# Moving the scaled receptance and key products of the pair loop from VectorE to GpSimd, with the spill order and semaphores that go with it

A Trainium2 kernel in raw Bass, reviewed for correctness before it was run.

## The reference

~~~python
import jax, jax.numpy as jnp
from jax import lax
import numpy as np
D_MODEL = 1024
BATCH = 1
SEQ = 512
DEPTH = 1
GRID_W = 64
CTX_LEN = 256
D_CONV = 512
CONV_W = 3
D_RWKV = 512
HEAD_SIZE = 64
N_RWKV_HEADS = D_RWKV // HEAD_SIZE
D_MIX = D_CONV + D_RWKV
D_DECAY_LORA = 64
D_AAA_LORA = 64
D_GATE_LORA = 128
COL_SIZES = (D_CONV, D_CONV, D_CONV, D_RWKV, D_RWKV, D_RWKV, D_GATE_LORA, D_DECAY_LORA, D_DECAY_LORA, D_AAA_LORA, D_AAA_LORA)
COL_SPLITS = (512, 1024, 1536, 2048, 2560, 3072, 3200, 3264, 3328, 3392)
D_IN_PROJ = 3 * D_CONV + 3 * D_RWKV + D_GATE_LORA + 2 * D_DECAY_LORA + 2 * D_AAA_LORA
N_KEYS = 128
N_EXPERTS = N_KEYS * N_KEYS
PEER_HEADS = 8
PEER_TOPK = 16
D_QUERY = 256
D_HALF = D_QUERY // 2
PEER_CHUNK = 128
NORM_EPS = 1e-6
LNX_EPS = 64e-5
kernel_name = 'hybrid_conv_rwkv7_peer_dit_layer'
def _rmsnorm(x, g):
    xf = x.astype(jnp.float32)
    xf = xf * lax.rsqrt(jnp.mean(xf * xf, axis=-1, keepdims=True) + NORM_EPS)
    return xf.astype(x.dtype) * g
def _modulate(h, shift, scale):
    return h * (1 + scale) + shift
def _neighbours(z):
    pad = [(0, 0)] * (z.ndim - 2) + [(1, 1), (0, 0)]
    zp = jnp.pad(z, pad)
    return zp[..., :-2, :], zp[..., 2:, :]
def _conv3(z, w):
    prev, nxt = _neighbours(z)
    return w[0] * prev + w[1] * z + w[2] * nxt
def _token_shift(z, mu_prev, mu_next):
    prev, nxt = _neighbours(z)
    return z + mu_prev * (prev - z) + mu_next * (nxt - z)
def _wkv_scan(s0, r, w, k, v, kk, a, reverse):
    xs = tuple(jnp.moveaxis(z, 1, 0) for z in (r, w, k, v, kk, a))
    def step(s, inp):
        r_t, w_t, k_t, v_t, kk_t, a_t = inp
        sa = jnp.einsum('bhvk,bhk->bhv', s, kk_t)
        s = (s * w_t[:, :, None, :]
             - sa[..., :, None] * (kk_t * a_t)[:, :, None, :]
             + v_t[..., :, None] * k_t[:, :, None, :])
        return s, jnp.einsum('bhvk,bhk->bhv', s, r_t)
    s_fin, ys = lax.scan(step, s0, xs, reverse=reverse)
    return s_fin, jnp.moveaxis(ys, 0, 1)
def _token_mixer(h, s0_fwd, s0_bwd, on_grid, with_output, w_in, w_out, conv_w, tshift_mu,
                 decay_w0, decay_w2, iclr_a0, iclr_a2, gate_w2, k_k, k_a, r_k, lnx_g, lnx_b):
    bsz, length, _ = h.shape
    (xb, xc_gate, xc, r, k, v, g_lo, wf_lo, wb_lo, af_lo, ab_lo) = jnp.split(h @ w_in, COL_SPLITS, axis=-1)
    def heads(z):
        return z.astype(jnp.float32).reshape(bsz, length, N_RWKV_HEADS, HEAD_SIZE)
    r = _token_shift(r, tshift_mu[0, 0], tshift_mu[1, 0])
    k = _token_shift(k, tshift_mu[0, 1], tshift_mu[1, 1])
    v = _token_shift(v, tshift_mu[0, 2], tshift_mu[1, 2])
    r_h, k_h, v_h = heads(r), heads(k), heads(v)
    kk = k_h * k_k.astype(jnp.float32).reshape(N_RWKV_HEADS, HEAD_SIZE)
    kk = kk * lax.rsqrt(jnp.sum(kk * kk, axis=-1, keepdims=True) + 1e-12)
    k_a_h = k_a.astype(jnp.float32).reshape(N_RWKV_HEADS, HEAD_SIZE)
    finals, outs = [], []
    for d, (lo_w, lo_a, s0) in enumerate(((wf_lo, af_lo, s0_fwd), (wb_lo, ab_lo, s0_bwd))):
        logw = -jax.nn.softplus(-(decay_w0[d] + jnp.tanh(lo_w) @ decay_w2[d]).astype(jnp.float32)) - 0.5
        decay = heads(jnp.exp(-jnp.exp(logw)))
        a = heads(jax.nn.sigmoid(iclr_a0[d] + lo_a @ iclr_a2[d]))
        k_d = k_h * (1 + (a - 1) * k_a_h)
        s_fin, y_d = _wkv_scan(s0, r_h, decay, k_d, v_h, kk, a, reverse=(d == 1))
        finals.append(s_fin)
        outs.append(y_d)
    if not with_output:
        return None, finals[0], finals[1]
    y = outs[0] + outs[1]
    mu = jnp.mean(y, axis=-1, keepdims=True)
    var = jnp.mean(jnp.square(y - mu), axis=-1, keepdims=True)
    y = ((y - mu) * lax.rsqrt(var + LNX_EPS)).reshape(bsz, length, D_RWKV) * lnx_g + lnx_b
    bonus = jnp.sum(r_h * k_h * r_k.astype(jnp.float32), axis=-1, keepdims=True) * v_h
    y = (y + bonus.reshape(bsz, length, D_RWKV)).astype(h.dtype)
    y_rwkv = y * (jax.nn.sigmoid(g_lo) @ gate_w2)
    z = xc_gate * xc
    if on_grid:
        rows = length // GRID_W
        z = _conv3(z.reshape(bsz, rows, GRID_W, D_CONV), conv_w).reshape(bsz, length, D_CONV)
    else:
        z = _conv3(z, conv_w)
    y_conv = xb * z
    out = jnp.concatenate([y_conv, y_rwkv], axis=-1) @ w_out
    return out, finals[0], finals[1]
def _peer(h, wq, subkeys, u, v):
    bsz, length, dim = h.shape
    chunks = h.reshape(-1, PEER_CHUNK, dim)
    def chunk_fn(hc):
        q = (hc @ wq).reshape(PEER_CHUNK, PEER_HEADS, 2, D_HALF)
        s = jnp.einsum('chsd,hskd->chsk', q, subkeys)
        vals, idx = lax.top_k(s, PEER_TOPK)
        cand = vals[:, :, 0, :, None] + vals[:, :, 1, None, :]
        cand_idx = idx[:, :, 0, :, None] * N_KEYS + idx[:, :, 1, None, :]
        sc, pos = lax.top_k(cand.reshape(PEER_CHUNK, PEER_HEADS, PEER_TOPK * PEER_TOPK), PEER_TOPK)
        ex = jnp.take_along_axis(cand_idx.reshape(PEER_CHUNK, PEER_HEADS, PEER_TOPK * PEER_TOPK), pos, axis=-1)
        g = jax.nn.softmax(sc.astype(jnp.float32), axis=-1).astype(hc.dtype)
        act = jax.nn.gelu(jnp.einsum('chkd,cd->chk', u[ex], hc), approximate=False)
        return jnp.einsum('chk,chkd->cd', g * act, v[ex])
    return lax.map(chunk_fn, chunks).reshape(bsz, length, dim)
def setup_inputs(seed: int = 0) -> dict:
    key = jax.random.key(seed)
    ks = jax.random.split(key, 25)
    L, D = DEPTH, D_MODEL
    def nrm(k, shape, s):
        return jax.random.normal(k, shape, jnp.float32) * s
    return {
        'x': nrm(ks[0], (BATCH, SEQ, D), 1.0),
        'c': nrm(ks[1], (BATCH, D), 1.0),
        'ctx': nrm(ks[2], (BATCH, CTX_LEN, D), 1.0),
        'c_ctx': nrm(ks[3], (D,), 1.0),
        'w_mod': nrm(ks[4], (L, D, 6 * D), 0.5 * D ** -0.5),
        'b_mod': nrm(ks[5], (L, 6 * D), 0.01),
        'norm_gains': 1.0 + nrm(ks[6], (L, 4, D), 0.05),
        'w_in': nrm(ks[7], (L, D, D_IN_PROJ), D ** -0.5),
        'w_out': nrm(ks[8], (L, D_MIX, D), D_MIX ** -0.5),
        'conv_w': nrm(ks[9], (L, CONV_W, D_CONV), CONV_W ** -0.5),
        'tshift_mu': jax.random.uniform(ks[10], (L, 2, 3, D_RWKV), jnp.float32, 0.0, 0.5),
        'decay_w0': jax.random.uniform(ks[11], (L, 2, D_RWKV), jnp.float32, -6.0, 0.0),
        'decay_w2': nrm(ks[12], (L, 2, D_DECAY_LORA, D_RWKV), 0.5 * D_DECAY_LORA ** -0.5),
        'iclr_a0': nrm(ks[13], (L, 2, D_RWKV), 0.5),
        'iclr_a2': nrm(ks[14], (L, 2, D_AAA_LORA, D_RWKV), 0.5 * D_AAA_LORA ** -0.5),
        'gate_w2': nrm(ks[15], (L, D_GATE_LORA, D_RWKV), D_GATE_LORA ** -0.5),
        'k_k': 0.85 + nrm(ks[16], (L, D_RWKV), 0.05),
        'k_a': 1.0 + nrm(ks[17], (L, D_RWKV), 0.05),
        'r_k': nrm(ks[18], (L, N_RWKV_HEADS, HEAD_SIZE), 0.1),
        'lnx_g': 1.0 + nrm(ks[19], (L, D_RWKV), 0.05),
        'lnx_b': nrm(ks[20], (L, D_RWKV), 0.01),
        'peer_wq': nrm(ks[21], (L, D, PEER_HEADS * D_QUERY), D ** -0.5),
        'peer_subkeys': nrm(ks[22], (L, PEER_HEADS, 2, N_KEYS, D_HALF), D_HALF ** -0.5),
        'peer_u': nrm(ks[23], (L, N_EXPERTS, D), D ** -0.5),
        'peer_v': nrm(ks[24], (L, N_EXPERTS, D), D ** -0.5),
    }
def reference(x, c, ctx, c_ctx, w_mod, b_mod, norm_gains, w_in, w_out, conv_w, tshift_mu,
              decay_w0, decay_w2, iclr_a0, iclr_a2, gate_w2, k_k, k_a, r_k, lnx_g, lnx_b,
              peer_wq, peer_subkeys, peer_u, peer_v):
    bsz = x.shape[0]
    s_zero = jnp.zeros((bsz, N_RWKV_HEADS, HEAD_SIZE, HEAD_SIZE), jnp.float32)
    for l in range(DEPTH):
        last = l == DEPTH - 1
        mp = dict(w_in=w_in[l], w_out=w_out[l], conv_w=conv_w[l], tshift_mu=tshift_mu[l],
                  decay_w0=decay_w0[l], decay_w2=decay_w2[l], iclr_a0=iclr_a0[l], iclr_a2=iclr_a2[l],
                  gate_w2=gate_w2[l], k_k=k_k[l], k_a=k_a[l], r_k=r_k[l], lnx_g=lnx_g[l], lnx_b=lnx_b[l])
        ng = norm_gains[l]
        mod_lat = (jax.nn.silu(c) @ w_mod[l] + b_mod[l])[:, None, :]
        sh1, sc1, gt1, sh2, sc2, gt2 = jnp.split(mod_lat, 6, axis=-1)
        mod_ctx = jax.nn.silu(c_ctx) @ w_mod[l] + b_mod[l]
        csh1, csc1, cgt1, csh2, csc2, cgt2 = jnp.split(mod_ctx, 6, axis=-1)
        hc = _modulate(_rmsnorm(ctx, ng[0]), csh1, csc1)
        yc, st_fwd, st_bwd = _token_mixer(hc, s_zero, s_zero, False, not last, **mp)
        hx = _modulate(_rmsnorm(x, ng[0]), sh1, sc1)
        yx, _, _ = _token_mixer(hx, st_fwd, st_bwd, True, True, **mp)
        x = x + gt1 * _rmsnorm(yx, ng[1])
        if not last:
            ctx = ctx + cgt1 * _rmsnorm(yc, ng[1])
        hx = _modulate(_rmsnorm(x, ng[2]), sh2, sc2)
        x = x + gt2 * _rmsnorm(_peer(hx, peer_wq[l], peer_subkeys[l], peer_u[l], peer_v[l]), ng[3])
        if not last:
            hc = _modulate(_rmsnorm(ctx, ng[2]), csh2, csc2)
            ctx = ctx + cgt2 * _rmsnorm(_peer(hc, peer_wq[l], peer_subkeys[l], peer_u[l], peer_v[l]), ng[3])
    return x
_drawn_inputs = setup_inputs
def setup_inputs(seed=0):
    import zlib
    import numpy as np
    out = dict(_drawn_inputs(seed))
    spreads = {}
    factors = {'lnx_b': 5.396}
    for name, (base, spread) in spreads.items():
        noise = np.random.default_rng([zlib.crc32(name.encode()), seed]).standard_normal(out[name].shape)
        drawn = base * np.exp(spread * noise) if base else spread * noise
        out[name] = __import__('jax').numpy.asarray(drawn.astype(out[name].dtype))
    for name, factor in factors.items():
        out[name] = (out[name] * factor).astype(out[name].dtype)
    return out
~~~

## The kernel before

This version passed the check below.

Parts that the change does not touch are left out, as marked.

~~~python
import concourse.bass as bass
from concourse import mybir
from contextlib import ExitStack
F32 = mybir.dt.float32
U32 = mybir.dt.uint32
ALU = mybir.AluOpType
ACT = mybir.ActivationFunctionType
AX = mybir.AxisListType
P = 128
D = 1024
KT = D // P
T = 512
TC = 256
TT = T + TC
NT = T // P
NTC = TC // P
GRID = 64
DH = 64
PAIRS = 4
C = 64
NCH = TT // C
NXC = T // C
NB = 4
MOD_SLABS = [(0, 256), (256, 512), (768, 512), (1280, 512), (1792, 256)]
NORM_EPS = 1e-6
LNX_EPS = 64e-5
DECAY = 0.6065306597126334
HEADS = 8
KEYS = 128
TOPK = 16
ROWS = [(0, 1, 16), (1, 1, 8), (2, 1, 5), (3, 1, 4), (4, 1, 3), (5, 3, 2), (8, 8, 1)]
PAIR_STEPS = 40
DT = 32
NCAND = sum(m * w for _, m, w in ROWS)
(MP_R, MP_K, MP_V, MN_R, MN_K, MN_V, W0_F, W0_B, A0_F, A0_B, K_K, K_A, R_K, LNX_G, LNX_B,
 CV0, CV1, CV2) = range(18)
NPAR = 18
(C0_R, C0_K, C0_V, OMKA) = range(18, 22)
NPP = 22
LINKS = 14
SUB = 16
TRI = DH // SUB * (SUB * DH + SUB)
RING = 8
def layer(nc, x, c, ctx_in, c_ctx, w_mod, b_mod, norm_gains, w_in, w_out, conv_w, tshift_mu,
          decay_w0, decay_w2, iclr_a0, iclr_a2, gate_w2, k_k, k_a, r_k, lnx_g, lnx_b,
          peer_wq, peer_subkeys, peer_u, peer_v, out):
    with ExitStack() as stack:
        _layer(nc, stack, x, c, ctx_in, c_ctx, w_mod, b_mod, norm_gains, w_in, w_out, conv_w, tshift_mu,
               decay_w0, decay_w2, iclr_a0, iclr_a2, gate_w2, k_k, k_a, r_k, lnx_g, lnx_b,
               peer_wq, peer_subkeys, peer_u, peer_v, out)
def _layer(nc, stack, x, c, ctx_in, c_ctx, w_mod, b_mod, norm_gains, w_in, w_out, conv_w, tshift_mu,
           decay_w0, decay_w2, iclr_a0, iclr_a2, gate_w2, k_k, k_a, r_k, lnx_g, lnx_b,
           peer_wq, peer_subkeys, peer_u, peer_v, out):
    ARENA = 53120
    MOD = ARENA - 2048 - 7 * D
    arena = stack.enter_context(nc.sbuf_tensor("arena", [P, ARENA], F32))
    psum_all = stack.enter_context(nc.psum_tensor("banks", [P, 8 * 512], F32))
# ... lines 58 to 75 left out
    def sem(name):
        return stack.enter_context(nc.semaphore(name))
# ... lines 78 to 89 left out
    gate = keep(PAIRS, T)
    pc_all = keep(2 * PAIRS, NCH)
    KEEP_END = keep.at
    cut = Cut(KEEP_END)
# ... lines 94 to 118 left out
    rraw = cut(T + 2)
    k_sh = cut(TT)
    v_sh = cut(TT)
    r_sh = cut(T)
    kk = cut(TT)
    sqk = cut(TT)
    decay_sig = cut(TT)
    aa = cut(2, TT)
    CS_AT = cut.at
    cs = cut(TT)
    CUM_AT = cut.at
    cum_before = cut(TT)
    cum_with = cut(TT)
    e1 = cut(TT)
    e2 = cut(TT)
    e3 = cut(TT)
    t1 = cut(TT)
    t2 = cut(TT)
    rk = cut(T)
    PP_AT = cut.at
    pp = cut(NPP)
    scan_keep = cut(TT)
    conv_in = [t1[:, 0:T], e1[:, 0:T]]
    xn_half = [xn[:, 2 * i:2 * i + 2].rearrange("p a b -> p (a b)").rearrange("p (k n) -> p k n", n=T) for i in range(2)]
    spare_half = yconv.rearrange("p a b -> p (a b)").rearrange("p (k n) -> p k n", n=T)
    row_weights = [[xn_half[0], xn_half[1]], [spare_half, xn_half[0]]]
    LOW_RANK_BANKS = [[(5, 6), (5, 6)], [(3, 4), (0, 1)]]
    CONV_BANKS = [(0, 2, 3), (5, 6, 7), (5, 6, 7), (5, 6, 7)]
    BKB_AT = cut.at
    BKb = cut(2, NCH, P)
    KRb = cut(2, NCH, P)
    VSb = cut(NCH, P)
    CO, XO = 1, TC + 3
    cut = Cut(KEEP_END)
    ZZ = cut(2, NB, DH)
    XX = cut(2, NB, DH)
    AA = cut(2, NB, DH)
    MBD2 = cut(2, NB, DH)
    BQ2 = cut(2, NB, P)
    QQ = [cut(2, NB * P) for _ in range(2)]
# ... lines 159 to 174 left out
    RB = cut(2, P)
    cut = Cut(PP_AT + NPP, MOD)
    MBD0, MBD1 = cut(2, NB, DH), cut(2, NB, DH)
    NBD = cut(2, NB, DH)
    base_rows = cut(4 * NB, SUB)
    Yb = cut(NXC, 2, 2, DH)
    LE, LO, SV, IK = [LE0, LE1, LE2, LE3], [LO0, LO1, LO2, LO3], [SV0, SV1, SV2, SV3], [IK0, IK1, IK2, IK3]
    BQ, MBD = [BQ0, BQ1, BQ2], [MBD0, MBD1, MBD2]
# ... lines 183 to 196 left out
    cut.at = MOD + 3 * D
    rows = cut(4, D)
    g1row, sh2row, a2row, g2row = (rows[:, i, :] for i in range(4))
    all_rows = rows.rearrange("p a b -> p (a b)")
    gn_stats = arena[:, ARENA - P:]
    skn = arena[:, KEEP_END:KEEP_END + 2 * D].rearrange("p (s n) -> p s n", n=P)
# ... lines 203 to 214 left out
    SC = arena[:, s3 - 2 * D:s3 + 8 * D].rearrange("p (t h k) -> p t h k", h=2 * HEADS, k=KEYS)
# ... lines 216 to 261 left out
    bk_dram = nc.dram_tensor("bk_scratch", [2 * PAIRS, P, NCH * P], F32, kind="Internal").ap()
    kr_dram = nc.dram_tensor("kr_scratch", [2 * PAIRS, P, NCH * P], F32, kind="Internal").ap()
    vs_dram = nc.dram_tensor("vs_scratch", [PAIRS, P, NCH * P], F32, kind="Internal").ap()
    tri_dram = nc.dram_tensor("tri_scratch", [2 * 2 * NB * TRI], F32, kind="Internal").ap()
    inv_dram = nc.dram_tensor("inv_scratch", [2, 2 * NB * 8, SUB * SUB], F32, kind="Internal").ap()
# ... lines 267 to 279 left out
    roots_made = sem("roots_made")
    vector_steps = sem("vector_steps")
    normed_rows = sem("normed_rows")
    rows_transposed = sem("rows_transposed")
    hT_latent = sem("hT_latent_columns")
    hT_context = sem("hT_context_columns")
    win_loaded = [sem(f"win_loaded{i}") for i in range(3)]
    projections_made = sem("projections_made")
    projections_evacuated = sem("projections_evacuated")
    lora_loaded = sem("lora_loaded")
    aux_products = sem("aux_products")
    aux_evacuated = sem("aux_evacuated")
    shifted = sem("shifted")
    kk_ready = sem("kk_ready")
    decay_sums = sem("decay_sums")
    decay_factors = sem("decay_factors")
    pair_dir_ready = sem("pair_dir_ready")
    vs_ready = sem("vs_ready")
    spilled_done = sem("spilled")
    pads_zeroed = sem("pads_zeroed")
    pair_params, pair_biases = sem("pair_params"), sem("pair_biases")
    bonus_product_in = sem("bonus_product_in")
    conv_steps = sem("conv_steps")
    bonus_made = sem("bonus_made")
    stage3_vector_done = sem("stage3_vector_done")
    masks_made = sem("masks_made")
    front_loaded = [sem(f"front_loaded{d}") for d in range(2)]
    values_loaded = [sem(f"values_loaded{d}") for d in range(2)]
    reads_loaded = [sem(f"reads_loaded{d}") for d in range(2)]
    identities_placed = sem("identities_placed")
    front_products = [sem(f"front_products{d}") for d in range(2)]
    front_scalar = [sem(f"front_scalar_moves{d}") for d in range(2)]
    front_vector = [sem(f"front_vector_moves{d}") for d in range(2)]
    back_products = [sem(f"back_products{d}") for d in range(2)]
    back_scalar = [sem(f"back_scalar_moves{d}") for d in range(2)]
    back_vector = [sem(f"back_vector_moves{d}") for d in range(2)]
    triangles_saved = sem("triangles_saved")
# ... lines 317 to 332 left out
    ROW_LOADS_BEFORE = [16, 0]
# ... lines 334 to 391 left out
    B = [psum[6], psum[7]]
    ORDER = [[0, 1, 2], [0, 2, 1]]
    ITEMS = [[0, 1, 2, 3], [3, 2, 1, 0]]
    FP = {"g": 1, "nT": 2, "bkT": 3, "vT": 4}
    FS = {"m": 1, "bk": 2, "v": 3}
    FV = {"ge": 1, "go": 2}
    BP = {"a0": 1, "z0": 2, "a1": 3, "t0": 4, "x1": 5, "q": 6}
    BS = {"x0": 1, "q": 2}
    BV = {"a0": 1, "z0": 2, "a1": 3, "x1": 4}
    NFP, NFS, NFV, NBP, NBS, NBV = (len(t) for t in (FP, FS, FV, BP, BS, BV))
    SUB_STEPS = 2 * (SUB - 2) + 2
    NBLK = 3 * PAIRS
    def bcast(m, rows, cols):
        w = cols.stop - cols.start
        return m[rows, cols].unsqueeze(1).broadcast_to([rows.stop - rows.start, NB, w])
    MOD_BLOCKS = [[0], [1], [2, 3]]
    CONTEXT_BANKS = [2, 5, 2, 5]
    LATENT_BANKS = [3, 4, 6, 7, 3, 4, 6, 7]
    MOD_ROWS = [psum[6][0:2, 0:256], psum[7][0:2, :], psum[6][0:2, :], psum[3][0:2, :], psum[1][0:2, 0:256]]
    LOW, HIGH, ALL = slice(0, DH), slice(DH, P), slice(0, P)
# ... lines 412 to 417 left out
    def head_rows(g):
        if g < 3:
            return ysum[:, g], ysum[:, 3]
        x = [slice(0, 2), slice(2, NXC)][g - 3]
        return ysum[:, 3, x], head_squares[:, x]
    def head_stats(g, i):
# ... lines 424 to 473 left out
    def sync4(sp, conv_load):
# ... lines 475 to 477 left out
        def front_loads(m):
            p = m // 3
            for d in range(2):
# ... lines 481 to 485 left out
                sp.dma_start(BKs[m % 2][:, d].rearrange("p a b -> p (a b)"), bk_dram[2 * p + d][:, src]).then_inc(front_loaded[d], 16)
                sp.dma_start(KRs[:, d].rearrange("p a b -> p (a b)"), kr_dram[2 * p + d][:, src]).then_inc(front_loaded[d], 16)
        def value_loads(m):
            for d in range(2):
# ... lines 490 to 492 left out
        def read_loads(m):
# ... lines 494 to 496 left out
            for d in range(2):
                src = own_slice(m, d)
                sp.dma_start(LE[m % 4][LOW, d, :], kr_dram[2 * p + d][LOW, src]).then_inc(reads_loaded[d], 16)
                sp.dma_start(LO[m % 4][HIGH, d, :], kr_dram[2 * p + d][HIGH, src]).then_inc(reads_loaded[d], 16)
        def triangles_out(m, d):
            if d == 0:
# ... lines 503 to 508 left out
            dst = tri_dram.rearrange("(d i h e) -> d h i e", d=2, h=2, e=TRI)[d][:, :, 0:DH * DH].rearrange("h i (r c) -> h r i c", c=DH)
            sp.dma_start(dst[0], tri[LOW, d]).then_inc(triangles_saved, 16)
            sp.dma_start(dst[1], tri[HIGH, d]).then_inc(triangles_saved, 16)
        def triangles_in(m):
            sp.wait_ge(triangles_saved, 64 * m + 64)
# ... lines 514 to 553 left out
        sp.wait_ge(aux_products, 7 * PAIRS)
        sp.wait_ge(spilled_done, 16 * 5 * PAIRS)
        sp.wait_ge(modulation_rows, 4 * PAIRS)
        front_loads(0)
# ... lines 558 to 625 left out
    def pool4(pool):
        pool.wait_ge(pair_dir_ready, 2 * PAIRS)
        pool.wait_ge(aux_products, 7 * PAIRS)
        pool.wait_ge(spilled_done, 16 * 5 * PAIRS)
        placed = [0]
        def identities(k):
# ... lines 632 to 636 left out
        S = slice(0, 8 * 2 * NB)
# ... lines 638 to 664 left out
        def spread(n):
# ... lines 666 to 669 left out
            for w, dst in enumerate((ZZ, XX)):
                for d in range(2):
# ... lines 672 to 674 left out
                    src = base_rows[:, at:at + NB].unsqueeze(2).broadcast_to([P, NB, DH // SUB, SUB])
                    nc.gpsimd.tensor_tensor(dst[:, d].rearrange("p i (a b) -> p i a b", b=SUB), src, own, ALU.mult).then_inc(base_spread, 1)
        def scale_rows():
            pool.wait_ge(bias_rows_loaded, 16 * 3)
# ... lines 679 to 697 left out
    def scalar4(act, conv_copy):
# ... lines 699 to 716 left out
        def pair_moved(p):
            act.wait_ge(y_transposed, p + 1)
            for h in range(2):
                move_tiles(p, slice(2 * h, 2 * h + 2), W2[0][:, 2 * P * h:2 * P * h + 2 * P]).then_inc(y_moved, 1)
        def turned_triangles(m, d):
            act.wait_ge(front_products[d], NFP * m + FP["nT"])
# ... lines 723 to 804 left out
    def vector4(dve, conv_rows):
# ... lines 806 to 828 left out
        def even_products(m, d):
# ... lines 830 to 840 left out
            nc.vector.tensor_tensor(BQ[m % 3][LOW, d, :, DH:P], g[LOW, :, DH:P], bcast(msk_e[:, d], LOW, slice(DH, P)), ALU.mult)
            nc.vector.tensor_tensor(v3(LE[m % 4][:, d])[HIGH], g[HIGH], bcast(msk_e[:, d], HIGH, ALL), ALU.mult).then_inc(front_vector[d], 1)
        def odd_products(m, d):
            g = v3(W1[d][:, :])
            dve.wait_ge(front_products[d], NFP * m + FP["g"])
            nc.vector.tensor_tensor(NBD[HIGH, d], g[HIGH, :, DH:P], bcast(msk_o[:, d], HIGH, slice(DH, P)), ALU.mult)
            nc.vector.tensor_tensor(BQ[m % 3][HIGH, d, :, 0:DH], g[HIGH, :, 0:DH], bcast(msk_o[:, d], HIGH, slice(0, DH)), ALU.mult)
            nc.vector.tensor_tensor(v3(LO[m % 4][:, d])[LOW], g[LOW], bcast(msk_o[:, d], LOW, ALL), ALU.mult).then_inc(front_vector[d], 1)
        def corrections(m, level):
            for d in range(2):
                dve.wait_ge(back_products[d], NBP * m + BP[["a0", "t0"][level]])
                nc.vector.tensor_tensor(AA[:, d], heads3(B[d]), bcast(lvl[:, d, level], ALL, LOW), ALU.mult).then_inc(back_vector[d], 1)
        def add_product(m, dst, step):
            for d in range(2):
                dve.wait_ge(back_products[d], NBP * m + BP[step])
                nc.vector.tensor_tensor(dst[:, d], heads3(B[d]), dst[:, d], ALU.add).then_inc(back_vector[d], 1)
        def gate_pair(p):
            dve.wait_ge(y_moved, 2 * p + 2)
# ... lines 859 to 911 left out
    def tensor4(pe, conv_product):
# ... lines 913 to 963 left out
        def four(f, s):
            for i in range(NB):
                m = f(i)
            m.then_inc(s, 1)
        def by_head(dst, left, right):
            for rows in (LOW, HIGH):
                m = nc.tensor.matmul(dst(rows), left(rows), right(rows), start=True, stop=True)
# ... lines 971 to 1086 left out
    HS = 2 * HEADS
    QUERY_BANKS = [psum[2], psum[0]]
    SUBKEY_BANKS = [4, 5, 4, 1]
    LATE_QUERY_BANKS, LATE_SCORE_BANKS = [psum[0], psum[2]], [psum[1], psum[0]]
    LAST = 12 * PAIRS
    def sync5(sp):
# ... lines 1093 to 1095 left out
        sp.wait_ge(chunk_applied, LAST - 8)
        def row(dst, src):
            sp.dma_start(dst, src.unsqueeze(0).broadcast_to([P, D])).then_inc(rows_loaded, 16)
        row(shift_g1row, b_mod[0, 2 * D:3 * D])
        for i in range(2):
# ... lines 1101 to 1123 left out
    def pool5(pool):
# ... lines 1125 to 1147 left out
        nc.gpsimd.iota(iot[:, 0:NCAND], pattern=[[1, NCAND]], base=0, channel_multiplier=0,
                       allow_small_or_imprecise_dtypes=True).then_inc(rows_finished, 1)
    def norm_row(t):
        return H2N[:, t, :] if t else H2N0
# ... lines 1152 to 1170 left out
    def move_columns(act, t):
        for h in range(2):
            act.wait_ge(h2_transposed, 2 * t + h + 1)
            dst = h2T[:, 4 * h:4 * h + 4, P * t - P:P * t] if t else h2T0[:, 4 * h:4 * h + 4]
            nc.scalar.activation(dst, v3(psum[h][:, :]), ACT.Identity).then_inc(h2_columns, 1)
    def norm_outputs(dve, t):
        dve.wait_ge(norm1_scalar, 4 * t + 2)
# ... lines 1178 to 1197 left out
    def scalar5(act):
# ... lines 1199 to 1213 left out
        act.wait_ge(y_transposed, PAIRS)
        move_tiles(PAIRS - 1, slice(0, 1), psum[4][:, 0:P]).then_inc(y_moved, 1)
        act.wait_ge(rows_finished, 6)
        square_outputs(act, 0, 0)
# ... lines 1218 to 1227 left out
        act.wait_ge(y_transposed, PAIRS + 1)
        move_tiles(PAIRS - 1, slice(1, NT), psum[1][:, 0:3 * P]).then_inc(y_moved, 1)
        queries(1)
        nc.scalar.activation(h2cur, H2N0, ACT.Identity).then_inc(h2_current, 1)
# ... lines 1232 to 1348 left out
    PO = [psum[6], psum[7]]
    NSL = TOPK
    LAST_HEAD = NT * HEADS - 1
    SUMMED = list(range(0, 14, 2))
    MULTIPLIED = [j for j in range(NSL) if j not in SUMMED]
    FOLDED_AFTER = MULTIPLIED.index(13)
    PRODUCTS = NSL * LAST_HEAD + len(MULTIPLIED)
# ... lines 1356 to 1378 left out
    def pool6(pool):
        def gather(kind, g, hi, j, first):
            ring, table, sems, used = [(u_ring, peer_u[0], u_rows, dots), (v_ring, peer_v[0], v_rows, experts_added)][kind]
            if not (first and hi == 0 and j < RING):
# ... lines 1383 to 1520 left out
    def vector6(dve):
        NL = LINKS
# ... lines 1523 to 1721 left out
    def tensor6(pe):
# ... lines 1723 to 1785 left out
        def last_products():
            for k, j in enumerate(MULTIPLIED):
# ... lines 1788 to 1790 left out
                for h in range(2):
                    m = nc.tensor.matmul(PO[h][:, :], diag[:, k % 4], row[:, 512 * h:512 * h + 512], start=False, stop=j == NSL - 1)
                m.then_inc(experts_added, 1)
                if k == FOLDED_AFTER:
                    pe.wait_ge(tail_rows_summed, len(SUMMED))
                    for h in range(2):
                        nc.tensor.matmul(PO[h][:, :], ident, tail_sum[:, 512 * h:512 * h + 512], start=False, stop=False)
        tiles6(pe, body, last_products)
    n_masks = 4 + 4 * 2 + 16 + 4 + 4 + 5 + 5
# ... lines 1800 to 1802 left out
    def _(sp):
# ... lines 1804 to 1862 left out
        sp.wait_ge(pads_zeroed, 1)
        pair_loads(0, True, False)
        with sp.Fori(1, PAIRS - 1) as p:
            pair_loads(p, False, False)
        pair_loads(PAIRS - 1, False, True)
        def conv_load(q, j):
            sp.wait_ge(projections_made, 3 * (q + PAIRS) + j + 1)
# ... lines 1870 to 1878 left out
    def _(pool):
# ... lines 1880 to 1892 left out
                                    pattern=[[-1, P]], channel_multiplier=1))
        put(nc.gpsimd.memset(head_ones[0:DH, 0:DH], 1.0))
        put(nc.gpsimd.memset(head_ones[DH:P, DH:P], 1.0))
        assert pool_masks(pool) == n_masks
        pool.wait_ge(hT_latent, KT)
        pool.wait_ge(hT_context, KT)
        n[0] = 0
        pool.wait_ge(silu_made, 2)
        for tile in (lora, kraw, vraw, rraw, VSb, KRb):
            put(nc.gpsimd.memset(tile, 0.0), pads_zeroed)
        nc.gpsimd.tensor_copy(silb, silu_col[:, :, 0:1].broadcast_to([P, KT, DT])).then_inc(silu_spread, 1)
        nc.gpsimd.memset(row_pick, 0.0).then_inc(silu_spread, 1)
        pool.wait_ge(silu_spread, 2)
        for g in range(P // DT):
            nc.gpsimd.memset(row_pick[DT * g:DT * g + 1, :], 1.0).then_inc(silu_spread, 1)
            pool.wait_ge(silu_spread, 3 + g)
        put(nc.gpsimd.memset(scan_keep, 1.0), pads_zeroed)
        put(nc.gpsimd.memset(scan_keep.rearrange("p (n c) -> p n c", c=C)[:, :, 0:1], 0.0), pads_zeroed)
        def spills(p):
            pool.wait_ge(vs_ready, 2 * p + 2)
            apart(pool)
            pool.dma_start(vs_dram[p], VSb.rearrange("p a b -> p (a b)")).then_inc(spilled_done, 16)
            for d in range(2):
                pool.wait_ge(pair_dir_ready, 2 * p + d + 1)
                apart(pool)
                pool.dma_start(bk_dram[2 * p + d], BKb[:, d].rearrange("p a b -> p (a b)")).then_inc(spilled_done, 16)
                pool.dma_start(kr_dram[2 * p + d], KRb[:, d].rearrange("p a b -> p (a b)")).then_inc(spilled_done, 16)
        spills(0)
        with pool.Fori(1, PAIRS) as p:
            spills(p)
        for stage in later_stages["pool"]:
            stage(pool)
    @block.scalar
    def _(act):
        act.wait_ge(cond_loaded, 32)
        nc.scalar.activation(ccs, cc, ACT.Sigmoid).then_inc(silu_made, 1)
        act.wait_ge(constants_made, 6)
        def move_mod_rows(i):
            at, w = MOD_SLABS[i]
            act.wait_ge(mod_products, i + 1)
            nc.scalar.activation(modrow[0:2, at:at + w], MOD_ROWS[i], ACT.Identity).then_inc(mod_rows_moved, 1)
        for i in range(NTC + NT):
            if i == NTC:
                move_mod_rows(0)
                move_mod_rows(1)
            elif i == NTC + 2:
                move_mod_rows(2)
            if i < NTC:
# ... lines 1941 to 1968 left out
            act.wait_ge(modulation_rows, 2 * s + 2)
            nc.scalar.activation(all_rows[:, bass.ds(s * T, T)], psum[7][:, 0:T], ACT.Identity).then_inc(modulation_rows_moved, 1)
        def pair(p, first):
            def aux(d, which):
                act.wait_ge(aux_products, 7 * p + [[1, 3], [2, 4]][d][which])
                if which == 0 and (d or not first):
                    act.wait_ge(decay_sums, 2 * p + d)
                if which == 1 and not first:
                    act.wait_ge(pair_dir_ready, 2 * p - 1 + d)
                dst, col = [decay_sig, aa[:, d]][which], 2 * which + d
                bx, bc = LOW_RANK_BANKS[d][which]
                nc.scalar.activation(dst[:, TC:TT], psum[bx][:, 0:T], ACT.Sigmoid, bias=bias4[:, col:col + 1])
                nc.scalar.activation(dst[:, 0:TC], psum[bc][:, 0:TC], ACT.Sigmoid,
                                     bias=bias4[:, col:col + 1]).then_inc(aux_evacuated, 1)
            def factors(d):
                act.wait_ge(decay_sums, 2 * p + d + 1)
                if d or not first:
                    act.wait_ge(pair_dir_ready, 2 * p + d)
                nc.scalar.activation(e1, cum_before, ACT.Exp, scale=-DECAY)
                nc.scalar.activation(e3, cum_with, ACT.Exp, scale=DECAY)
                nc.scalar.activation(e2, cum_with, ACT.Exp, scale=-DECAY).then_inc(decay_factors, 1)
            act.wait_ge(projections_made, 3 * p + 4)
            if first:
                act.wait_ge(pads_zeroed, 8)
            else:
                act.wait_ge(shifted, 3 * p)
            nc.scalar.activation(kraw[:, XO:XO + T], psum[0][:, 0:T], ACT.Identity)
            nc.scalar.activation(kraw[:, CO:CO + TC], psum[1][:, 0:TC], ACT.Identity).then_inc(projections_evacuated, 1)
            act.wait_ge(pair_biases, p + 1)
            aux(0, 0)
            act.wait_ge(projections_made, 3 * p + 5)
            nc.scalar.activation(rraw[:, 1:1 + T], psum[2][:, 0:T], ACT.Identity).then_inc(projections_evacuated, 1)
            if not first:
                move_row(2 * p - 1)
            aux(1, 0)
            aux(0, 1)
            aux(1, 1)
            act.wait_ge(shifted, 3 * p + 1)
            nc.scalar.activation(sqk, k_sh, ACT.Square, scale=pp[:, K_K:K_K + 1]).then_inc(kk_ready, 1)
            move_parts(p, 0)
            act.wait_ge(projections_made, 3 * p + 6)
            nc.scalar.activation(vraw[:, XO:XO + T], psum[3][:, 0:T], ACT.Identity)
            nc.scalar.activation(vraw[:, CO:CO + TC], psum[4][:, 0:TC], ACT.Identity).then_inc(projections_evacuated, 1)
            act.wait_ge(aux_products, 7 * p + 5)
            nc.scalar.activation(t2[:, TC:TT], psum[5][:, 0:T], ACT.Sqrt, bias=eps[:, 1:2])
            nc.scalar.activation(t2[:, 0:TC], psum[6][:, 0:TC], ACT.Sqrt, bias=eps[:, 1:2]).then_inc(aux_evacuated, 1)
            move_row(2 * p)
            factors(0)
            move_parts(p, 1)
            act.wait_ge(shifted, 3 * p + 3)
            if not first:
                act.wait_ge(spilled_done, 16 * 5 * p)
            v_c = v_sh.rearrange("p (n c) -> p n c", c=C)
            nc.scalar.activation(VSb[0:DH, :, DH:P], v_c[0:DH], ACT.Identity).then_inc(vs_ready, 1)
            nc.scalar.activation(VSb[DH:P, :, 0:DH], v_c[DH:P], ACT.Identity).then_inc(vs_ready, 1)
            act.wait_ge(aux_products, 7 * p + 6)
            nc.scalar.activation(gate[:, p, :], psum[2][:, 0:T], ACT.Identity).then_inc(aux_evacuated, 1)
            factors(1)
        pair(0, True)
        with act.Fori(1, PAIRS) as p:
            pair(p, False)
        act.wait_ge(pair_dir_ready, 2 * PAIRS)
        credit(act, conv_steps, 8)
        def conv_copy(q):
            act.wait_ge(projections_made, 3 * q + 3 * PAIRS + 4)
            act.wait_ge(conv_steps, 4 * q + 4)
            nc.scalar.activation(conv_in[q % 2], psum[CONV_BANKS[q][0]][:, 0:T], ACT.Identity).then_inc(projections_evacuated, 1)
        conv_copy(0)
        move_row(2 * PAIRS - 1)
        conv_copy(1)
        scalar4(act, conv_copy)
        for stage in later_stages["scalar"]:
            stage(act)
    @block.vector
    def _(dve):
        n_dv = [0]
        dve.wait_ge(silu_made, 1)
        nc.vector.tensor_tensor(silu_col.rearrange("p k v -> p v k"), cc, ccs, ALU.mult).then_inc(silu_made, 1)
        def normed(t):
            src = ctxn[:, t, :] if t < NTC else xn[:, t - NTC, :]
            dve.wait_ge(roots_made, t + 1)
# ... lines 2050 to 2078 left out
        nc.vector.tensor_copy(bias4, par[:, 0, W0_F:W0_F + 4]).then_inc(pair_biases, 1)
        def chunks(a):
            return a.rearrange("p (n c) -> p n c", c=C)
        def pair(p, first):
            n_dv[0] = 0
            base = p * PAIR_STEPS
            def link(ins):
                n_dv[0] += 1
                ins.then_inc(vector_steps, 1)
                dve.wait_ge(vector_steps, base + n_dv[0])
            def shift(raw, off, cols, dst, dst0, c0, mp, mn):
                o = dst[:, dst0:dst0 + cols]
                link(nc.vector.tensor_scalar(o, raw[:, off:off + cols], pp[:, c0:c0 + 1], None, ALU.mult))
                link(nc.vector.scalar_tensor_tensor(o, raw[:, off - 1:off - 1 + cols], pp[:, mp:mp + 1], o, ALU.mult, ALU.add))
                return nc.vector.scalar_tensor_tensor(o, raw[:, off + 1:off + 1 + cols], pp[:, mn:mn + 1], o, ALU.mult, ALU.add)
            if not first:
                dve.wait_ge(aux_evacuated, 6 * p)
            nc.vector.tensor_copy(pp[:, 0:NPAR], par[:, p, :]).then_inc(pair_params, 1)
            dve.wait_ge(pair_params, 6 * p + 1)
            nc.vector.tensor_scalar(pp[:, C0_R:C0_R + 3], pp[:, MP_R:MP_R + 3], -1.0, 1.0, ALU.mult, ALU.add).then_inc(pair_params, 1)
            nc.vector.tensor_scalar(pp[:, OMKA:OMKA + 1], pp[:, K_A:K_A + 1], -1.0, 1.0, ALU.mult, ALU.add).then_inc(pair_params, 1)
            dve.wait_ge(pair_params, 6 * p + 3)
            nc.vector.tensor_tensor(pp[:, C0_R:C0_R + 3], pp[:, C0_R:C0_R + 3], pp[:, MN_R:MN_R + 3], ALU.subtract).then_inc(pair_params, 3)
            dve.wait_ge(pair_params, 6 * p + 6)
            dve.wait_ge(projections_evacuated, 3 * p + 4)
            link(shift(kraw, CO, TC, k_sh, 0, C0_K, MP_K, MN_K))
            shift(kraw, XO, T, k_sh, TC, C0_K, MP_K, MN_K).then_inc(shifted, 1)
            def cumulate(d):
                dve.wait_ge(aux_evacuated, 6 * p + 1 + d)
                if d or not first:
                    dve.wait_ge(decay_factors, 2 * p + d)
                link(nc.vector.tensor_tensor_scan(cs, scan_keep, decay_sig, 0.0, ALU.mult, ALU.add))
                if d == 0:
                    link(nc.vector.tensor_copy(cum_with, cs))
                    nc.vector.tensor_tensor(cum_before, cs, decay_sig, ALU.subtract).then_inc(decay_sums, 1)
                else:
                    tot = chunks(cs)[:, :, C - 1:C].broadcast_to([P, NCH, C])
                    link(nc.vector.tensor_tensor(chunks(cum_before), tot, chunks(cs), ALU.subtract))
                    nc.vector.tensor_tensor(cum_with, cum_before, decay_sig, ALU.add).then_inc(decay_sums, 1)
            def products(d):
                dve.wait_ge(decay_factors, 2 * p + d + 1)
                dve.wait_ge(aux_evacuated, 6 * p + 3 + d)
                if not first:
                    dve.wait_ge(spilled_done, 16 * 5 * p)
                link(nc.vector.tensor_scalar(t1, aa[:, d], pp[:, K_A:K_A + 1], pp[:, OMKA:OMKA + 1], ALU.mult, ALU.add))
                link(nc.vector.tensor_tensor(t1, t1, k_sh, ALU.mult))
                k3 = chunks(t1)
                f1, f2, f3, kk3, r3 = chunks(e1), chunks(e2), chunks(e3), chunks(kk), chunks(r_sh)
                lo, hi = slice(0, DH), slice(DH, P)
                link(nc.vector.tensor_tensor(BKb[lo, d, :, DH:P], k3[lo], f3[lo], ALU.mult))
                link(nc.vector.tensor_tensor(BKb[hi, d, :, 0:DH], k3[hi], f3[hi], ALU.mult))
                link(nc.vector.scalar_tensor_tensor(t1, kk, -1.0, aa[:, d], ALU.mult, ALU.mult))
                link(nc.vector.tensor_tensor(BKb[lo, d, :, 0:DH], k3[lo], f3[lo], ALU.mult))
                link(nc.vector.tensor_tensor(BKb[hi, d, :, DH:P], k3[hi], f3[hi], ALU.mult))
                link(nc.vector.tensor_tensor(KRb[lo, d, :, 0:DH], kk3[lo], f1[lo], ALU.mult))
                link(nc.vector.tensor_tensor(KRb[hi, d, :, DH:P], kk3[hi], f1[hi], ALU.mult))
                link(nc.vector.tensor_tensor(KRb[lo, d, TC // C:, DH:P], r3[lo], f2[lo, TC // C:], ALU.mult))
                link(nc.vector.tensor_tensor(KRb[hi, d, TC // C:, 0:DH], r3[hi], f2[hi, TC // C:], ALU.mult))
                at = C - 1 if d == 0 else 0
                nc.vector.tensor_copy(pc_all[:, p * 2 + d, :], f2[:, :, at]).then_inc(pair_dir_ready, 1)
            cumulate(0)
            dve.wait_ge(projections_evacuated, 3 * p + 5)
            shift(rraw, 1, T, r_sh, 0, C0_R, MP_R, MN_R).then_inc(shifted, 1)
            dve.wait_ge(shifted, 3 * p + 2)
            nc.vector.scalar_tensor_tensor(rk, r_sh, pp[:, R_K:R_K + 1], k_sh[:, TC:TT], ALU.mult, ALU.mult).then_inc(bonus_product_in, 1)
            dve.wait_ge(projections_evacuated, 3 * p + 6)
            if not first:
                dve.wait_ge(vs_ready, 2 * p)
            link(shift(vraw, CO, TC, v_sh, 0, C0_V, MP_V, MN_V))
            shift(vraw, XO, T, v_sh, TC, C0_V, MP_V, MN_V).then_inc(shifted, 1)
            dve.wait_ge(aux_evacuated, 6 * p + 5)
            link(nc.vector.reciprocal(t2, t2))
            link(nc.vector.scalar_tensor_tensor(kk, k_sh, pp[:, K_K:K_K + 1], t2, ALU.mult, ALU.mult))
            products(0)
            dve.wait_ge(aux_products, 7 * p + 7)
            dve.wait_ge(shifted, 3 * p + 3)
            nc.vector.tensor_tensor(bonus[:, p, :], psum[7][:, 0:T], v_sh[:, TC:TT], ALU.mult).then_inc(bonus_made, 1)
            cumulate(1)
            dve.wait_ge(aux_evacuated, 6 * p + 4)
            nc.vector.tensor_copy(bias4, par[:, p + 1, W0_F:W0_F + 4]).then_inc(pair_biases, 1)
            products(1)
            return n_dv[0]
        n = pair(0, True)
        assert n == PAIR_STEPS, n
        with dve.Fori(1, PAIRS) as p:
            pair(p, False)
        def rows_of(a):
            return a.rearrange("p (n c) -> p n c", c=GRID)
        def conv_rows(q):
            banks = CONV_BANKS[q]
            nc.vector.tensor_copy(pp[:, 0:NPAR], par[:, q, :]).then_inc(pair_params, 1)
            dve.wait_ge(pair_params, q + 6 * PAIRS + 1)
            dve.wait_ge(projections_evacuated, q + 3 * PAIRS + 4)
            dve.wait_ge(projections_made, 3 * q + 3 * PAIRS + 5)
            nc.vector.tensor_tensor(t2[:, 0:T], conv_in[q % 2], psum[banks[1]][:, 0:T], ALU.mult).then_inc(conv_steps, 1)
            dve.wait_ge(conv_steps, 4 * q + 9)
            nc.vector.tensor_scalar(cs[:, 0:T], t2[:, 0:T], pp[:, CV1:CV1 + 1], None, ALU.mult).then_inc(conv_steps, 1)
            dve.wait_ge(conv_steps, 4 * q + 10)
            z, o = rows_of(t2[:, 0:T]), rows_of(cs[:, 0:T])
            nc.vector.scalar_tensor_tensor(o[:, :, 1:], z[:, :, :-1], pp[:, CV0:CV0 + 1], o[:, :, 1:],
                                           ALU.mult, ALU.add).then_inc(conv_steps, 1)
            dve.wait_ge(conv_steps, 4 * q + 11)
            nc.vector.scalar_tensor_tensor(o[:, :, :-1], z[:, :, 1:], pp[:, CV2:CV2 + 1], o[:, :, :-1],
                                           ALU.mult, ALU.add).then_inc(conv_steps, 1)
            dve.wait_ge(conv_steps, 4 * q + 12)
# ... lines 2184 to 2191 left out
    def _(pe):
# ... lines 2193 to 2264 left out
        def low_rank(which):
            src = [lo_w, lo_a][which]
            for d, rows in enumerate((LOW, HIGH)):
                nc.tensor.matmul(psum[LOW_RANK_BANKS[d][which][0]][:, 0:T], lora[rows, d, which, :], src[rows, TC:TT], start=True, stop=True)
            for d, rows in enumerate((LOW, HIGH)):
                nc.tensor.matmul(psum[LOW_RANK_BANKS[d][which][1]][:, 0:TC], lora[rows, d, which, :], src[rows, 0:TC], start=True,
                                 stop=True).then_inc(aux_products, 1)
        def parts_of_row(p, e, first):
            if first:
# ... lines 2274 to 2283 left out
        def sum_of_parts(s):
            pe.wait_ge(modulation_rows_moved, 2 * s + 1)
            nc.tensor.matmul(psum[7][:, 0:T], row_pick, row_parts, start=True, stop=True).then_inc(modulation_rows, 1)
        def pair(p, first):
            pe.wait_ge(projections_evacuated, 3 * p + 3)
# ... lines 2289 to 2310 left out
            nc.tensor.matmul(psum[5][:, 0:T], head_ones, sqk[:, TC:TT], start=True, stop=True)
            nc.tensor.matmul(psum[6][:, 0:TC], head_ones, sqk[:, 0:TC], start=True, stop=True).then_inc(aux_products, 1)
            parts_of_row(p, 1, False)
            pe.wait_ge(projections_evacuated, 3 * p + 5)
            nc.tensor.matmul(psum[2][:, 0:T], gw, lo_g, start=True, stop=True).then_inc(aux_products, 1)
            pe.wait_ge(bonus_product_in, p + 1)
            pe.wait_ge(modulation_rows_moved, 4 * p + 3)
            nc.tensor.matmul(psum[7][:, 0:T], head_ones, rk, start=True, stop=True).then_inc(aux_products, 1)
        pair(0, True)
        with pe.Fori(1, PAIRS) as p:
# ... lines 2321 to 2349 left out
_INS = ['x', 'c', 'ctx', 'c_ctx', 'w_mod', 'b_mod', 'norm_gains', 'w_in', 'w_out', 'conv_w', 'tshift_mu',
        'decay_w0', 'decay_w2', 'iclr_a0', 'iclr_a2', 'gate_w2', 'k_k', 'k_a', 'r_k', 'lnx_g', 'lnx_b',
        'peer_wq', 'peer_subkeys', 'peer_u', 'peer_v']
_OUTS = [((1, 512, 1024), 'float32')]
def kernel(**inputs):
# ... lines 2355 to 2360 left out
    for name in _INS:
# ... lines 2362 to 2365 left out
        args.append(nc.dram_tensor(f"in_{name}_dram", a.shape, _mybir.dt.from_np(a.dtype), kind="ExternalInput").ap())
    for i, (shape, dtype) in enumerate(_OUTS):
        dt = _mybir.dt.from_np(_np.dtype(dtype))
        args.append(nc.dram_tensor(f"out_{i}_dram", shape, dt, kind="ExternalOutput").ap())
# ... lines 2370 to 2374 left out
~~~

## The change

The pair loop of stage 3 is bound by VectorE, while GpSimd only issues the spill DMAs. The change gives GpSimd the four `KRb` multiplications of each direction (`kk * e1` and `r_sh * e2`), just before it spills `KRb` to `kr_scratch`. Two new semaphores, `keys_normed` and `reads_scaled`, tell GpSimd when `kk` is ready and tell ScalarE and VectorE when `e1`, `e2`, `kk` and `r_sh` may be overwritten. VectorE's step count per pair drops from 40 to 31.

~~~diff
--- before.py
+++ after.py
@@ -28,9 +28,9 @@
 HEADS = 8
 KEYS = 128
 TOPK = 16
 ROWS = [(0, 1, 16), (1, 1, 8), (2, 1, 5), (3, 1, 4), (4, 1, 3), (5, 3, 2), (8, 8, 1)]
-PAIR_STEPS = 40
+PAIR_STEPS = 31
 DT = 32
 NCAND = sum(m * w for _, m, w in ROWS)
 (MP_R, MP_K, MP_V, MN_R, MN_K, MN_V, W0_F, W0_B, A0_F, A0_B, K_K, K_A, R_K, LNX_G, LNX_B,
  CV0, CV1, CV2) = range(18)
@@ -294,8 +294,10 @@
     decay_sums = sem("decay_sums")
     decay_factors = sem("decay_factors")
     pair_dir_ready = sem("pair_dir_ready")
     vs_ready = sem("vs_ready")
+    keys_normed = sem("keys_normed")
+    reads_scaled = sem("reads_scaled")
     spilled_done = sem("spilled")
     pads_zeroed = sem("pads_zeroed")
     pair_params, pair_biases = sem("pair_params"), sem("pair_biases")
     bonus_product_in = sem("bonus_product_in")
@@ -1907,20 +1909,37 @@
             nc.gpsimd.memset(row_pick[DT * g:DT * g + 1, :], 1.0).then_inc(silu_spread, 1)
             pool.wait_ge(silu_spread, 3 + g)
         put(nc.gpsimd.memset(scan_keep, 1.0), pads_zeroed)
         put(nc.gpsimd.memset(scan_keep.rearrange("p (n c) -> p n c", c=C)[:, :, 0:1], 0.0), pads_zeroed)
-        def spills(p):
+        def scale_reads(p, d, first):
+            def chunks(a):
+                return a.rearrange("p (n c) -> p n c", c=C)
+            pool.wait_ge(decay_factors, 2 * p + d + 1)
+            pool.wait_ge(keys_normed, p + 1)
+            pool.wait_ge(shifted, 3 * p + 2)
+            if not first:
+                pool.wait_ge(spilled_done, 16 * 5 * p)
+            f1, f2, kk3, r3 = chunks(e1), chunks(e2), chunks(kk), chunks(r_sh)
+            later = slice(TC // C, NCH)
+            k = [0]
+            for rows, own, other in ((LOW, LOW, HIGH), (HIGH, HIGH, LOW)):
+                for dst, a, f in ((KRb[rows, d, :, own], kk3[rows], f1[rows]), (KRb[rows, d, later, other], r3[rows], f2[rows, later])):
+                    k[0] += 1
+                    nc.gpsimd.tensor_tensor(dst, a, f, ALU.mult).then_inc(reads_scaled, 1)
+                    pool.wait_ge(reads_scaled, 8 * p + 4 * d + k[0])
+        def spills(p, first):
             pool.wait_ge(vs_ready, 2 * p + 2)
             apart(pool)
             pool.dma_start(vs_dram[p], VSb.rearrange("p a b -> p (a b)")).then_inc(spilled_done, 16)
             for d in range(2):
+                scale_reads(p, d, first)
+                pool.dma_start(kr_dram[2 * p + d], KRb[:, d].rearrange("p a b -> p (a b)")).then_inc(spilled_done, 16)
                 pool.wait_ge(pair_dir_ready, 2 * p + d + 1)
                 apart(pool)
                 pool.dma_start(bk_dram[2 * p + d], BKb[:, d].rearrange("p a b -> p (a b)")).then_inc(spilled_done, 16)
-                pool.dma_start(kr_dram[2 * p + d], KRb[:, d].rearrange("p a b -> p (a b)")).then_inc(spilled_done, 16)
-        spills(0)
+        spills(0, True)
         with pool.Fori(1, PAIRS) as p:
-            spills(p)
+            spills(p, False)
         for stage in later_stages["pool"]:
             stage(pool)
     @block.scalar
     def _(act):
@@ -1983,8 +2002,9 @@
             def factors(d):
                 act.wait_ge(decay_sums, 2 * p + d + 1)
                 if d or not first:
                     act.wait_ge(pair_dir_ready, 2 * p + d)
+                    act.wait_ge(reads_scaled, 8 * p + 4 * d)
                 nc.scalar.activation(e1, cum_before, ACT.Exp, scale=-DECAY)
                 nc.scalar.activation(e3, cum_with, ACT.Exp, scale=DECAY)
                 nc.scalar.activation(e2, cum_with, ACT.Exp, scale=-DECAY).then_inc(decay_factors, 1)
             act.wait_ge(projections_made, 3 * p + 4)
@@ -2027,8 +2047,9 @@
         pair(0, True)
         with act.Fori(1, PAIRS) as p:
             pair(p, False)
         act.wait_ge(pair_dir_ready, 2 * PAIRS)
+        act.wait_ge(reads_scaled, 8 * PAIRS)
         credit(act, conv_steps, 8)
         def conv_copy(q):
             act.wait_ge(projections_made, 3 * q + 3 * PAIRS + 4)
             act.wait_ge(conv_steps, 4 * q + 4)
@@ -2122,23 +2143,21 @@
                     dve.wait_ge(spilled_done, 16 * 5 * p)
                 link(nc.vector.tensor_scalar(t1, aa[:, d], pp[:, K_A:K_A + 1], pp[:, OMKA:OMKA + 1], ALU.mult, ALU.add))
                 link(nc.vector.tensor_tensor(t1, t1, k_sh, ALU.mult))
                 k3 = chunks(t1)
-                f1, f2, f3, kk3, r3 = chunks(e1), chunks(e2), chunks(e3), chunks(kk), chunks(r_sh)
+                f2, f3 = chunks(e2), chunks(e3)
                 lo, hi = slice(0, DH), slice(DH, P)
                 link(nc.vector.tensor_tensor(BKb[lo, d, :, DH:P], k3[lo], f3[lo], ALU.mult))
                 link(nc.vector.tensor_tensor(BKb[hi, d, :, 0:DH], k3[hi], f3[hi], ALU.mult))
                 link(nc.vector.scalar_tensor_tensor(t1, kk, -1.0, aa[:, d], ALU.mult, ALU.mult))
                 link(nc.vector.tensor_tensor(BKb[lo, d, :, 0:DH], k3[lo], f3[lo], ALU.mult))
                 link(nc.vector.tensor_tensor(BKb[hi, d, :, DH:P], k3[hi], f3[hi], ALU.mult))
-                link(nc.vector.tensor_tensor(KRb[lo, d, :, 0:DH], kk3[lo], f1[lo], ALU.mult))
-                link(nc.vector.tensor_tensor(KRb[hi, d, :, DH:P], kk3[hi], f1[hi], ALU.mult))
-                link(nc.vector.tensor_tensor(KRb[lo, d, TC // C:, DH:P], r3[lo], f2[lo, TC // C:], ALU.mult))
-                link(nc.vector.tensor_tensor(KRb[hi, d, TC // C:, 0:DH], r3[hi], f2[hi, TC // C:], ALU.mult))
                 at = C - 1 if d == 0 else 0
                 nc.vector.tensor_copy(pc_all[:, p * 2 + d, :], f2[:, :, at]).then_inc(pair_dir_ready, 1)
             cumulate(0)
             dve.wait_ge(projections_evacuated, 3 * p + 5)
+            if not first:
+                dve.wait_ge(reads_scaled, 8 * p)
             shift(rraw, 1, T, r_sh, 0, C0_R, MP_R, MN_R).then_inc(shifted, 1)
             dve.wait_ge(shifted, 3 * p + 2)
             nc.vector.scalar_tensor_tensor(rk, r_sh, pp[:, R_K:R_K + 1], k_sh[:, TC:TT], ALU.mult, ALU.mult).then_inc(bonus_product_in, 1)
             dve.wait_ge(projections_evacuated, 3 * p + 6)
@@ -2147,9 +2166,12 @@
             link(shift(vraw, CO, TC, v_sh, 0, C0_V, MP_V, MN_V))
             shift(vraw, XO, T, v_sh, TC, C0_V, MP_V, MN_V).then_inc(shifted, 1)
             dve.wait_ge(aux_evacuated, 6 * p + 5)
             link(nc.vector.reciprocal(t2, t2))
-            link(nc.vector.scalar_tensor_tensor(kk, k_sh, pp[:, K_K:K_K + 1], t2, ALU.mult, ALU.mult))
+            if not first:
+                dve.wait_ge(reads_scaled, 8 * p)
+            nc.vector.scalar_tensor_tensor(kk, k_sh, pp[:, K_K:K_K + 1], t2, ALU.mult, ALU.mult).then_inc(keys_normed, 1)
+            dve.wait_ge(keys_normed, p + 1)
             products(0)
             dve.wait_ge(aux_products, 7 * p + 7)
             dve.wait_ge(shifted, 3 * p + 3)
             nc.vector.tensor_tensor(bonus[:, p, :], psum[7][:, 0:T], v_sh[:, TC:TT], ALU.mult).then_inc(bonus_made, 1)
~~~

## The check

The check is the build for the chip, then a run in the instruction-level simulator with its race detector on. The run must end, and the outputs must be finite and agree with the reference within bounds. The ways it can end:

A. it passes
B. a data race: two accesses to the same memory (SBUF, PSUM or DRAM) that nothing orders, a PSUM bank conflict among them
C. a semaphore race: a wait that different increments can meet, or an increment or clear that is not ordered with a wait and can change what the wait sees
D. deadlock or hang: instructions wait on each other for ever, whether the build finds the cycle, the simulator stops, or the run times out
E. NaN or inf turns up in an output or on the way
F. wrong values: finite, but they differ from the reference by more than the check allows
G. a read of memory that was never written or still holds another tile's data, or an access out of bounds
H. the build refuses the kernel: no space, an operand or instruction that the hardware rules do not allow, or a check of the builder such as low-precision accumulation
I. the chip stops the program with an error

## The review, before the run

**Step count.** `link` calls per pair are now: k shift 5, `cumulate(0)` 2, r shift 2, v shift 5, reciprocal 1, `products` 7 + 7, `cumulate(1)` 2. That makes 31, so `assert n == PAIR_STEPS` holds and `base = p * PAIR_STEPS` stays aligned. The `kk` product left the chain and has its own `keys_normed` increment and wait, so VectorE's later reads of `kk` remain ordered.

**`e1`, `e2`.** ScalarE writes them in `factors(d)`, and VectorE and GpSimd read them. GpSimd waits `decay_factors, 2 * p + d + 1`, the value VectorE already uses. Before overwriting, ScalarE waits `reads_scaled, 8 * p + 4 * d`. That is 4 before (0, d=1), 8 before (1, d=0) and 12 before (1, d=1), exactly the products of all earlier directions. `conv_in[1]` aliases `e1`, and ScalarE waits `reads_scaled, 8 * PAIRS` before `conv_copy`.

**`kk`, `r_sh`.** VectorE writes both once per pair, and both rewrites wait `reads_scaled, 8 * p`. GpSimd waits `keys_normed, p + 1` and `shifted, 3 * p + 2`. `shifted` rises in the order k, r, v on one engine, so 3p+2 means r is finished. A later value does no harm.

**`KRb`.** GpSimd waits after each product, up to `8 * p + 4 * d + 4`, before issuing the kr DMA. The zero padding is also written on GpSimd, through `put`. Context chunks of the other half are never overwritten, because `later` is 4..12, eight chunks that match `r_sh`'s 512 columns. The row and half pairing matches the removed lines.

**`spilled_done`.** The wait for `16 * 5 * p` comes after this pair's vs DMA has been issued on the same semaphore, so its 16 increments might seem able to stand in for an unfinished older spill. They cannot. The vs DMA follows `vs_ready, 2 * p + 2`, and ScalarE raises that only after its own `spilled_done, 16 * 5 * p`. All older spills are therefore complete first. VectorE's wait in `products(1)` already overlapped current spills in the version that passed.

**Deadlock.**
- `factors(1)` needs `scale_reads(p, 0)`. That needs `vs_ready` 2p+2, raised earlier on ScalarE, plus `factors(0)`, `kk` and r.
- VectorE's `8 * p` wait needs only work of pair p-1, and `cumulate(0)` comes before it.
- bk DMA waits `pair_dir_ready` after the products, and nothing in the products depends on that DMA.

No cycle is found.

**Stage 4 reuse.** `pool4` and `sync4` wait `spilled_done, 16 * 5 * PAIRS`. The kr DMA now follows the GpSimd products, so this covers the new readers too. bk still follows `pair_dir_ready`, so VectorE's completion is covered as well. The visible early VectorE work, `conv_rows`, writes `t2`, `cs` and `pp`, none of which GpSimd reads. An early VectorE write in hidden lines over `kk`, `r_sh` or `e2` would be a race unless a wait puts it behind the GpSimd reads, since VectorE's own `link` waits used to cover the moved reads.

**Operands and numerics.** All operands are SBUF fp32, and each instruction starts every operand at the same partition, 0 or 64. GpSimd touches no PSUM, and the products are the same fp32 multiplications. `spread` already uses `nc.gpsimd.tensor_tensor` with `ALU.mult`. Two more semaphores should fit, but the total in use is not visible.

**Least trusted place.** The kr DMA now directly follows `pool.wait_ge(reads_scaled, ...)` with no `apart(pool)`, while the vs and bk DMAs keep one between wait and DMA. Before, kr followed the bk DMA, not a wait. `apart` is not shown. If it separates a register-valued wait from a DMA with a dynamic address, this line could be refused at build. Memory order does not depend on it, because the wait precedes the DMA in GpSimd's stream.

Chances: A 71%, B 9%, C 5%, D 4%, E 1%, F 3%, G 1%, H 5%, I 1%.
Forecast: A.

## The result

The version passed the check. It also gave the right result on a Trainium2 chip.

## An earlier try

An earlier version of this change failed with a data race:

~~~text
RaceCondition: Single-core race (core 0)
WRITE(arena) without proper synchronization with prior op READ(arena) which is Pool instruction #122, but this WRITE is only synchronized with Pool instructions through #119.
Prior Instruction I-911 :  PL TensorTensor wait:S[spilled]>=R[Pool_tmp_878] out=[dt.float32@arena_set+42770:[[53120, 64], [128, 12], [1, 64]]] in=[dt.float32@arena_set+26876:[[53120, 64], [1, 768]], dt.float32@arena_set+33020:[[53120, 64], [1, 768]]] op=AluOpType.mult  update:S[reads_scaled]++1
Current Instruction I-6240 : ACT Activation wait:S[conv_steps]>=8 out=[dt.float32@arena_set+33020:[[53120, 128], [1, 512]]] in=[dt.float32@banks_set+2560:[[4096, 128], [1, 512]], 0, 1, 0] func=ActivationFunctionType.Identity  update:S[projections_evacuated]++1
~~~

From that version to this one:

~~~diff
--- before.py
+++ after.py
@@ -2042,18 +2042,19 @@
             nc.scalar.activation(VSb[0:DH, :, DH:P], v_c[0:DH], ACT.Identity).then_inc(vs_ready, 1)
             nc.scalar.activation(VSb[DH:P, :, 0:DH], v_c[DH:P], ACT.Identity).then_inc(vs_ready, 1)
             act.wait_ge(aux_products, 7 * p + 6)
             nc.scalar.activation(gate[:, p, :], psum[2][:, 0:T], ACT.Identity).then_inc(aux_evacuated, 1)
             factors(1)
         pair(0, True)
         with act.Fori(1, PAIRS) as p:
             pair(p, False)
         act.wait_ge(pair_dir_ready, 2 * PAIRS)
+        act.wait_ge(reads_scaled, 8 * PAIRS)
         credit(act, conv_steps, 8)
         def conv_copy(q):
             act.wait_ge(projections_made, 3 * q + 3 * PAIRS + 4)
             act.wait_ge(conv_steps, 4 * q + 4)
             nc.scalar.activation(conv_in[q % 2], psum[CONV_BANKS[q][0]][:, 0:T], ACT.Identity).then_inc(projections_evacuated, 1)
         conv_copy(0)
         move_row(2 * PAIRS - 1)
         conv_copy(1)
         scalar4(act, conv_copy)
~~~

## Which parts matter

Each of these was run through the same check:

- the change without its part at lines 2141 to 2151 (from `shift(rraw, 1, T, r_sh, 0, C0_R, MP_R, MN_R).then_inc(shifted, 1)`) of the kernel before: was refused by the build ("AssertionError: 32 /   line 2387, in kernel: layer(nc, *args) /   line 48, in layer: _layer(nc, stack, x, c, ctx_in, c_ctx, w_mod, b_mod, norm_gains, w_in, w_out, conv_w, tshift_mu,")

## Why

The change moves four multiplications per direction, and their reads, from VectorE to GpSimd. `pair_dir_ready` is raised by VectorE after its own products, so it no longer shows that the multiplications have read `e1`, `e2`, `kk` and `r_sh`. Every later writer of these buffers must be ordered behind the GpSimd reads, by a wait on `reads_scaled` or on something that follows it.

**`e1` after the pair loop.** `conv_in` is `[t1[:, 0:T], e1[:, 0:T]]`, so `conv_copy(1)` overwrites the first 512 columns of `e1`. The earlier try had only `act.wait_ge(pair_dir_ready, 2 * PAIRS)` there, and the detector reported a ScalarE write at offset 33020 over a Pool multiplication's read at 33020. The wait on 8p+4 in `factors(1)` covers the d=0 products of each pair, so the uncovered reads are those of the last pair's d=1. `act.wait_ge(reads_scaled, 8 * PAIRS)` covers them: 4 pairs of 8 increments give 32. Adding that one line was the whole difference between the failing and the passing version.

**`e1` and `e2` inside the loop.** GpSimd reads them after `decay_factors, 2 * p + d + 1`. ScalarE rewrites them only after `act.wait_ge(reads_scaled, 8 * p + 4 * d)`, which counts all products of earlier directions. At p=1, d=0 that is 8, the two directions of pair 0. A count 4 lower could have let ScalarE overwrite factors still being read (not run).

**`r_sh` and `kk`.** VectorE waits `reads_scaled, 8 * p` before the r shift. The same wait before the `kk` product comes later in the same stream and asks for the same value, so it adds no order. In the other direction, `keys_normed, p + 1` and `shifted, 3 * p + 2` hold GpSimd until both tensors are written.

**`KRb` and the spills.** GpSimd waits after each product, so all four have completed before the kr DMA is issued. The next pair's products wait `spilled_done, 16 * 5 * p`. The vs DMA of pair p also counts on that semaphore, but it is issued after `vs_ready, 2 * p + 2`. ScalarE raises that value only behind its own wait for the same 80p, so the new increments cannot stand in for old ones.

**No cycle.** In `pair`, ScalarE writes `VSb` and raises `vs_ready`, and later enters `factors(1)`. In `spills`, GpSimd waits for `vs_ready`, issues the vs DMA and then runs `scale_reads(p, 0, first)`, which brings `reads_scaled` to 8p+4. So ScalarE waits in `factors(1)` for GpSimd products whose waits on ScalarE (`vs_ready` and `decay_factors`) it has already met. With `factors(1)` moved ahead of the `VSb` copies, each engine would have waited for the other (not run).

**Step count.** Leaving out the part at lines 2141 to 2151 gave "AssertionError: 32". That part takes the `kk` product off the `link` chain, so the full change counts 31 and agrees with `PAIR_STEPS = 31`.

**Not settled.** The build stopped that partial version at the assert, so the run does not show whether the `reads_scaled` waits in that part are needed. No run tried removing the waits in `factors` or the per-product waits. Stage 4 reuse in the lines left out rests on the clean pass and the chip result.

## On a chip

This version gave the right result on a Trainium2 chip; that does not rule out a fault under other timings. The Trainium skill's GPSIMD page says consecutive Pool instructions do not order the eight cores against each other; in the code the four products of a direction write separate parts of `KRb`, and each is followed by a wait. Nothing shown tells whether the move saves time, and the skill's SBUF page says VectorE instructions with two SBUF inputs contend with GpSimd reads.

## The review in hindsight

The forecast was right. The deciding step was to follow `e1` past the loop: "`conv_in[1]` aliases `e1`, and ScalarE waits `reads_scaled, 8 * PAIRS` before `conv_copy`". That is the place where the earlier try raced, and the review closed it with the line that fixed it. The step count of 31 is borne out by the partial version that stopped at 32, one `link` more. The argument that the vs DMA's increments cannot replace older spills was worked out from ScalarE's own wait and stands.

The least trusted place, the missing `apart(pool)` before the kr DMA, did no harm. That doubt rested on a helper whose body is left out. The alias was a place where the change had really removed an order, because `pair_dir_ready` had stopped covering the readers of `e1`; the review had checked it and found it closed. For `e1` the review states the new wait without saying why the old one no longer sufficed. It also does not notice that the wait before the `kk` product repeats the one before the r shift.

## What to carry to other kernels

When work moves to another engine, a semaphore that stood for "the old engine is past its reads" stops covering the moved reads, unless the old engine waits for them before raising it. List each later writer of each moved input, aliases under other names and code after the loop included, and find the new wait that covers it; here the one missing wait was for a buffer reused after the loop as `conv_in`. Recount any hard-coded step total when a link leaves the chain, since the counts in the waits are built on it.
